# A change to a kernel

A Trainium2 kernel in Tile. Each change is traced through the code before it is run; then its result is given, and at the end why.

## The inputs

From the reference program:

~~~python
D_MODEL = 1024
BATCH = 1
SEQ = 2048
DEPTH = 1
DEC_BATCH = 1
DEC_SEQ = 32
PAST_LEN = 2048
CHUNK = 64
PAST_CHUNKS = 8
BAND = PAST_CHUNKS * CHUNK
W_LRU = D_MODEL // 2
LRU_BLOCKS = 8
LRU_BLOCK = W_LRU // LRU_BLOCKS
CONV_W = 4
RG_C = 8.0
HEAD_DIM = 64
W_ATT = D_MODEL // 2
N_HEADS = W_ATT // HEAD_DIM
MAX_REL = 256
PLE_DIM = 256
EPS = 1e-6
NEG = -1e30
IN_WIDTH = 2 * W_LRU + 4 * W_ATT
SPLITS = [W_LRU, 2 * W_LRU, 2 * W_LRU + W_ATT, 2 * W_LRU + 2 * W_ATT, 2 * W_LRU + 3 * W_ATT]
kernel_name = 'hybrid_rglru_chunkband_stream_step'
_drawn_inputs = setup_inputs
def setup_inputs(seed: int = 0) -> dict:
    key = jax.random.key(seed)
    ks = jax.random.split(key, 32)
    nrm = lambda k, s, sc: jax.random.normal(k, s, jnp.float32) * sc
    keep_s = min(BAND, PAST_LEN)
    u = jax.random.uniform(ks[20], (DEPTH, W_LRU), jnp.float32, 0.9, 0.999) ** (1.0 / RG_C)
    return {
        'x_prompt': nrm(ks[0], (BATCH, SEQ, D_MODEL), 1.0),
        'x_sample': nrm(ks[1], (DEC_BATCH, DEC_SEQ, D_MODEL), 1.0),
        'p_prompt': nrm(ks[2], (DEPTH, BATCH, SEQ, PLE_DIM), 1.0),
        'p_sample': nrm(ks[3], (DEPTH, DEC_BATCH, DEC_SEQ, PLE_DIM), 1.0),
        'cache_k': nrm(ks[4], (DEPTH, DEC_BATCH, keep_s, N_HEADS, HEAD_DIM), 1.0),
        'cache_v': nrm(ks[5], (DEPTH, DEC_BATCH, keep_s, N_HEADS, HEAD_DIM), 1.0),
        'state_conv': nrm(ks[6], (DEPTH, DEC_BATCH, CONV_W - 1, W_LRU), 1.0),
        'state_lru': nrm(ks[7], (DEPTH, DEC_BATCH, W_LRU), 0.5),
        'norm_g': 1.0 + nrm(ks[8], (DEPTH, D_MODEL), 0.01),
        'w_in': nrm(ks[9], (DEPTH, D_MODEL, IN_WIDTH), D_MODEL ** -0.5),
        'conv_w': nrm(ks[10], (DEPTH, CONV_W, W_LRU), CONV_W ** -0.5),
        'conv_b': nrm(ks[11], (DEPTH, W_LRU), 0.01),
        'gate_a_w': nrm(ks[12], (DEPTH, LRU_BLOCKS, LRU_BLOCK, LRU_BLOCK), LRU_BLOCK ** -0.5),
        'gate_a_b': nrm(ks[13], (DEPTH, W_LRU), 0.01),
        'gate_x_w': nrm(ks[14], (DEPTH, LRU_BLOCKS, LRU_BLOCK, LRU_BLOCK), LRU_BLOCK ** -0.5),
        'gate_x_b': nrm(ks[15], (DEPTH, W_LRU), 0.01),
        'lru_lambda': jnp.log(u / (1.0 - u)),
        'q_norm_g': 1.0 + nrm(ks[16], (DEPTH, HEAD_DIM), 0.01),
        'k_norm_g': 1.0 + nrm(ks[17], (DEPTH, HEAD_DIM), 0.01),
        'rel_bias': nrm(ks[18], (DEPTH, 2 * MAX_REL + 1, N_HEADS), 0.1),
        'w_out': nrm(ks[19], (DEPTH, W_LRU + W_ATT, D_MODEL), (W_LRU + W_ATT) ** -0.5),
        'ple_norm_g': 1.0 + nrm(ks[21], (DEPTH, D_MODEL), 0.01),
        'w_ple_gate': nrm(ks[22], (DEPTH, D_MODEL, D_MODEL), D_MODEL ** -0.5),
        'w_ple_proj': nrm(ks[23], (DEPTH, PLE_DIM, D_MODEL), PLE_DIM ** -0.5),
    }
def setup_inputs(seed=0):
    import zlib
    import numpy as np
    out = dict(_drawn_inputs(seed))
    spreads = {}
    factors = {'cache_k': 2.861,
     'norm_g': 5.959,
     'gate_a_b': 53.511,
     'gate_x_b': 34.258,
     'q_norm_g': 8.0,
     'k_norm_g': 5.711,
     'rel_bias': 8.0,
     'ple_norm_g': 64.0,
     'conv_b': 6.633}
    for name, (base, spread) in spreads.items():
        noise = np.random.default_rng([zlib.crc32(name.encode()), seed]).standard_normal(out[name].shape)
        drawn = base * np.exp(spread * noise) if base else spread * noise
        out[name] = __import__('jax').numpy.asarray(drawn.astype(out[name].dtype))
    for name, factor in factors.items():
        out[name] = (out[name] * factor).astype(out[name].dtype)
    return out
~~~

## The kernel

This version passes the check below. Parts that the changes do not touch are left out, as marked.

~~~python
import math
from contextlib import ExitStack, nullcontext
import concourse.bass as bass
import concourse.tile as tile
from concourse import mybir
from concourse._compat import with_exitstack
F32 = mybir.dt.float32
F16 = mybir.dt.float16
BF16 = mybir.dt.bfloat16
U32 = mybir.dt.uint32
AF = mybir.ActivationFunctionType
OP = mybir.AluOpType
AX = mybir.AxisListType
PSUM = bass.MemoryType.PSUM
DRAM = bass.MemoryType.DRAM
D = 1024
SEQ = 2048
NS = 32
NT = SEQ // 128
CW = 256
NCH = SEQ // CW
H = 8
HD = 64
EPS = 1e-6
EXPMASK = 0x7F800000
LN1024 = 10.0 * math.log(2.0)
SAMPLE = -1
LAG, SP = 5, 3
@with_exitstack
def hybrid_layer(
# ... lines 31 to 33 left out
    w_in, gate_a_w, gate_x_w, w_out, w_ple_gate, w_ple_proj,
    cols, gains, rel_bias,
    y_prompt, y_sample, out_pk, out_pv, out_sk, out_sv, out_small,
):
    nc = tc.nc
    def pool(name, bufs=1, space=None, stack=ctx, side="left"):
        kw = dict(name=name, bufs=bufs)
        if space is not DRAM:
            kw["side"] = side
        if space is not None:
            kw["space"] = space
        if space is not DRAM:
            kw["reuse_waits"] = "tile"
        return stack.enter_context(tc.tile_pool(**kw))
    cp = pool("const")
    dp = pool("dram", space=DRAM)
    sm = pool("small", bufs=2)
    col = cp.tile([128, 64], F32, name="col")
    nc.sync.dma_start(col, cols)
    gq_b = cp.tile([128, HD], F32, name="gq_b")
    gk_b = cp.tile([128, HD], F32, name="gk_b")
    G, PG, CWT, CB, BA, BX, LAM, SCV, SLR = 0, 8, 16, 32, 36, 40, 44, 48, 60
    def c1(name, n=1):
        return cp.tile([128, n], F32, name=name)
    pw = c1("pw", 8)
    nc.vector.memset(pw, -0.5)
    def floor2(dst, src):
        nc.vector.tensor_scalar(dst, src, 1e-30, None, op0=OP.max)
        nc.vector.tensor_scalar(dst.bitcast(U32), dst.bitcast(U32), EXPMASK, None, op0=OP.bitwise_and)
    ident, ones = cp.tile([128, 128], BF16, name="ident"), cp.tile([128, 128], BF16, name="ones")
    nc.vector.memset(ones, 1.0)
    nc.gpsimd.affine_select(out=ident, in_=ones, compare_op=OP.is_equal, fill=0.0, base=0, pattern=[[-1, 128]],
                            channel_multiplier=1)
    def all_max(dst, src, after=None):
        p2 = sm.tile([128, 1], F32, tag="p2", name="p2")
        floor2(p2, src)
        dg = sm.tile([128, 128], BF16, tag="dg", name="dg", bufs=1)
        nc.vector.tensor_scalar(dg, ident, p2, None, op0=OP.mult)
        ps = ps_m.tile([128, 128], F32, tag="m", name="psm")
        with tc.issue_after(after.ins) if after else nullcontext():
            nc.tensor.matmul(ps, lhsT=ones, rhs=dg, start=True, stop=True)
        nc.vector.tensor_reduce(dst, ps, axis=AX.X, op=OP.max)
    def rstd(dst, ssq, mul, add, n=1):
        R = dst.shape[0]
        nc.gpsimd.tensor_scalar(dst, ssq, mul, add, op0=OP.mult, op1=OP.add)
        nc.gpsimd.tensor_tensor(dst, dst, pw[:R, :n], op=OP.pow)
    def absmax(dst, src):
        nc.vector.tensor_reduce(dst, src, axis=AX.X if len(src.shape) == 2 else AX.XY, op=OP.max,
                                apply_absolute_value=True)
    cAf, cLf = c1("cAf", 2), c1("cLf", 2)
    gmax = c1("gmax", 2)
    gb = c1("gb", 2)
    mbL = c1("mbL", NCH + 1)
    u_q, u_k, u_v, u_g, u_pe, u_xl, u_gl = (c1(f"u{j}") for j in range(7))
    u_out, u_pg = ([c1(f"u{n}{j}") for j in range(2)] for n in ("o", "p"))
    e_q, e_k, ratC = (c1(f"e{j}") for j in range(3))
    scP, nscP, iscP, ratS, sS, mbS, mgq = (c1(f"s{j}") for j in range(7))
    gkq0, gkqP, gkS = (c1(f"gkq{j}", HD) for j in range(3))
    gqS = gkq0
    xT_s = cp.tile([128, 16, NS], F16, name="xT_s")
    hl_s = cp.tile([128, 2, 4, NS], F16, name="hl_s")
    def rows(i):
        return NS if i == SAMPLE else 128
    def spool(name, shape, dtype, sample):
        return [dp.tile(shape, dtype, name=f"{name}{t}") for t in range(NT)] + [dp.tile(sample, dtype, name=f"{name}s")]
# ... lines 99 to 101 left out
    hl_d = [dp.tile([128, 2, 4, 128], F16, name=f"hld{t}") for t in range(NT)]
    kc_d = [dp.tile([128, 2, 1024], F16, name=f"kcd{j}") for j in range(4)]
    bias_d = dp.tile([128, H, 640], F32, name="biasd")
    att_s = dp.tile([NS, 512], F32, name="attds")
    wo_d = [dp.tile([128, 8, 2, 512], F16, name=f"wod{j}") for j in range(2)]
    wg_d = [dp.tile([128, 8, 2, 512], F16, name=f"wgd{j}") for j in range(2)]
    we_d = dp.tile([128, 2, 2, 2, 512], F16, name="wed")
    def w_max(absums, after=None):
        m = sm.tile([128, 1], F32, tag="m", name="m")
        nc.vector.tensor_reduce(m, absums, axis=AX.X, op=OP.max)
        ma = sm.tile([128, 1], F32, tag="ma", name="ma")
        all_max(ma, m, after)
        return ma
    def w_factors(ma, gcol, gsrc, u, u_mul):
# ... lines 116 to 119 left out
        r = sm.tile([128, 1], F32, tag="r", name="r")
        nc.vector.reciprocal(r, ma)
        nc.vector.tensor_scalar(u, ma, u_mul / mul, None, op0=OP.mult)
        sg = sm.tile([128, 8], F32, tag="sg", name="sg")
# ... lines 124 to 128 left out
    def split(hi, lo, src, s, hi_eng="pool"):
        if hi_eng == "pool":
            nc.gpsimd.tensor_scalar(hi, src, s, 1.0, op0=OP.mult, op1=OP.mult)
        elif hi_eng == "act":
            nc.scalar.activation(hi, src, AF.Copy, scale=s)
        else:
            nc.vector.tensor_scalar(hi, src, s, None, op0=OP.mult)
        nc.vector.scalar_tensor_tensor(lo, src, s, hi, op0=OP.mult, op1=OP.subtract)
    def T(tag, shape, dtype, bufs, p):
        return p.tile(shape, dtype, tag=tag, name=tag, bufs=bufs)
    def bc(v, R, n=HD):
        return v.unsqueeze(2).to_broadcast([R, v.shape[-1], n])
    def heads(t, R):
        return t[:R].rearrange("p (h d) -> p h d", h=H)
    def gain(g, R):
        return g[:R].unsqueeze(1).to_broadcast([R, H, HD])
    def products(ps, R, l, r, first, last):
        for j, (a, e) in enumerate(((0, 0), (0, 1), (1, 0))):
            if R == NS:
                m = nc.tensor.matmul(ps[j * NS:(j + 1) * NS], lhsT=l(a), rhs=r(e), start=first, stop=last)
            else:
                m = nc.tensor.matmul(ps[:R], lhsT=l(a), rhs=r(e), start=first and j == 0, stop=last and j == 2)
        return m
    def sum3(z, ps):
        nc.scalar.activation(z[:NS], ps[:NS], AF.Copy)
        for j in range(1, 3):
            nc.vector.tensor_tensor(z[:NS], ps[j * NS:(j + 1) * NS], z[:NS], op=OP.add)
# ... lines 156 to 164 left out
    ps_x = pool("ps_x", bufs=3, space=PSUM, stack=esl)
# ... lines 166 to 171 left out
    def Tp(tag, shape, dtype=F32, bufs=1):
        return (pv if tag in ("t512", "vTo", "ga") else pr).tile(shape, dtype, tag=tag, name=tag, bufs=bufs)
    xraw, xTa, xT = {}, {}, {}
    def load_x(i):
        x = Tp("x", [128, D], F32, 1)
        nc.sync.dma_start(x[:rows(i)], x_sample[0] if i == SAMPLE else x_prompt[0, i * 128:(i + 1) * 128, :])
        xraw[i] = x
    def prep_x(i):
        R, x = rows(i), xraw.pop(i)
        xn = Tp("xn", [128, 2, D], F16)
        ssq = sm.tile([128, 1], F32, tag="ssq", name="ssq")
        nc.scalar.activation(xn[:R, 0], x[:R], AF.Square, scale=2.0 ** -8, accum_out=ssq[:R])
        rs = sm.tile([128, 1], F32, tag="rs", name="rs")
        rstd(rs[:R], ssq[:R], 2.0 ** -14, EPS * 2.0 ** -20)
        split(xn[:R, 0], xn[:R, 1], x[:R], rs[:R])
        if i == SAMPLE:
            t = xT_s
        else:
            if i % 2 == 0:
                xT[i // 2] = T("xT", [128, 2, 16, 128], F16, 2, xtp)
            t = xT[i // 2][:, i % 2]
        xTa[i] = t
        return nc.sync.dma_start_transpose(out=t, in_=xn[:R].rearrange("p a b -> p (a b)"))
    wA = {b: wp.tile([128, 8, 2, 512], F16, tag="w", name=f"wA{b}") for b in (1, 0, 2, 3)}
    wl = [wlp.tile([128, 8, 2, 512], F16, name=f"wl{j}") for j in range(2)]
    wA[4], wA[5] = wl
    uA = {0: u_q, 1: u_k, 2: u_v, 3: u_g, 4: u_xl, 5: u_gl}
    def load_w_in(b, sts):
        c0 = 1024 + b * 512 if b < 4 else (b - 4) * 512
        for j in range(4):
            d = nc.sync.dma_start(sts[j], w_in[0, j * 256:(j + 1) * 256, c0:c0 + 512].rearrange("(k p) n -> p k n", p=128))
        return d
    HACT = {1: (1, 3, 5, 7)}
    def prep_w_in(b, sts):
        a = sm.tile([128, 4], F32, tag="abs4", name="abs4")
        for j in range(4):
            junk = Tp("hlA", [128, D], BF16, 2)
            nc.scalar.activation(junk, sts[j].rearrange("p a b -> p (a b)"), AF.Abs, accum_out=a[:, j:j + 1])
        with tc.high_priority():
            ma = w_max(a)
            sg = w_factors(ma, 0, G, uA[b], 2.0 ** -10)
        w = wA[b]
        for k in range(8):
            split(w[:, k, 0], w[:, k, 1], sts[k // 2][:, k % 2], sg[:, k:k + 1],
                  "act" if k in HACT.get(b, (0, 4)) else "pool")
    pj, last_mm = {}, []
    def proj(i, b):
        R = rows(i)
        ps = ps_p.tile([128, 512], F32, tag="p", name="psp")
        for k in range(8):
            m = products(ps, R, lambda a: xTa[i][:, a * 8 + k, :R], lambda e: wA[b][:, k, e], k == 0, k == 7)
        last_mm[:] = [m]
        if i == SAMPLE:
            z = Tp("t512", [128, 512], F32, 2)
            sum3(z, ps)
            ps = z
        pj[i, b] = ps
        POST[b](i)
    def head_norm(ps, R, mul, add):
        sq = Tp("t512", [128, 512], F32, 2)
        nc.scalar.activation(sq[:R], ps[:R], AF.Square)
        ssq = sm.tile([128, H], F32, tag="ssqh", name="ssqh")
        nc.vector.tensor_reduce(ssq[:R], heads(sq, R), axis=AX.X, op=OP.add)
        f = sm.tile([128, H], F32, tag="fh", name="fh")
        rstd(f[:R], ssq[:R], mul, add[:R], H)
        return f
    def post_k(i):
# ... lines 239 to 242 left out
        if i == SAMPLE or i >= NT - 4:
            ko = Tp("t512", [128, 512], F32, 2)
            nc.gpsimd.tensor_tensor(heads(ko, R), heads(kf, R), gain(gk_b, R), op=OP.mult)
            nc.sync.dma_start(out_sk if i == SAMPLE else out_pk[(i - NT + 4) * 128:(i - NT + 5) * 128, :], ko[:R])
        nc.gpsimd.tensor_tensor(heads(kf, R), heads(kf, R), gain(gkS if i == SAMPLE else gkqP, R), op=OP.mult)
        kN = Tp("kN", [128, H, 2, HD], F16)
        nc.scalar.activation(kN[:R, :, 0], heads(kf, R), AF.Copy)
        nc.vector.tensor_tensor(kN[:R, :, 1], heads(kf, R), kN[:R, :, 0], op=OP.subtract)
        t = Tp("kTo", [128, H, 128], F16, 1)
        nc.sync.dma_start_transpose(out=t[:, :, :R], in_=kN[:R].rearrange("p a b d -> p (a b d)"))
        nc.sync.dma_start(kv_d[i][:, 0, :H * R].rearrange("p (h n) -> p h n", h=H), t[:, :, :R])
    def post_q(i):
# ... lines 255 to 258 left out
        if i == SAMPLE:
            nc.gpsimd.tensor_tensor(heads(qf, R), heads(qf, R), gain(gqS, R), op=OP.mult)
        qN = Tp("qN", [128, 2, 512], F16)
        nc.scalar.activation(qN[:R, 0], qf[:R], AF.Copy)
        nc.gpsimd.tensor_tensor(qN[:R, 1], qf[:R], qN[:R, 0], op=OP.subtract)
        t = Tp("qTo", [128, 8, 128], F16, 1)
        nc.sync.dma_start_transpose(out=t[:, :, :R], in_=qN[:R].rearrange("p a b -> p (a b)"))
        nc.sync.dma_start(q_d[i], t[:, :, :R])
    def post_v(i):
        R, ps = rows(i), pj.pop((i, 2))
        t = Tp("vTo", [128, 2, 512], F16, 2)
        nc.scalar.activation(t[:R, 0], ps[:R], AF.Copy, scale=2.0 ** -20)
        nc.vector.scalar_tensor_tensor(t[:R, 1], ps[:R], 2.0 ** -20, t[:R, 0], op0=OP.mult, op1=OP.subtract)
        if i == SAMPLE or i >= NT - 4:
            vo = Tp("t512", [128, 512], F32, 2)
            nc.scalar.activation(vo[:R], ps[:R], AF.Copy, scale=u_v[:R])
            nc.sync.dma_start(out_sv if i == SAMPLE else out_pv[(i - NT + 4) * 128:(i - NT + 5) * 128, :], vo[:R])
        nc.sync.dma_start(kv_d[i][:R, 1], t[:R].rearrange("p a b -> p (a b)"))
    def post_g(i):
        R, ps = rows(i), pj.pop((i, 3))
        sg = Tp("t512", [128, 512], F32, 2)
        nc.scalar.activation(sg[:R], ps[:R], AF.Sigmoid, scale=u_g[:R])
        t = Tp("ga", [128, 512], F32, 1)
        nc.vector.scalar_tensor_tensor(t[:R], ps[:R], u_g[:R], sg[:R], op0=OP.mult, op1=OP.mult)
        nc.sync.dma_start(ga_d[i], t[:R])
    POST = {0: post_q, 1: post_k, 2: post_v, 3: post_g}
    def stg_tile():
        return T("stg", [128, 2, 512], F32, 3, pr)
    def background():
        def load(src):
            st = stg_tile()
            nc.sync.dma_start(st, src)
            return st
        def cache(src, j):
            return src[0, 0, j * 256:(j + 1) * 256].rearrange("(t p) h d -> p t (h d)", p=128)
        def bound(src):
            m = sm.tile([128, 2], F32, tag="ckm", name="ckm")
            for j in range(2):
                st = load(cache(src, j))
                yield
                absmax(m[:, j:j + 1], st)
            nc.vector.tensor_tensor(m[:, 0:1], m[:, 0:1], m[:, 1:2], op=OP.max)
            a = sm.tile([128, 1], F32, tag="cka", name="cka")
            for _ in range(4):
                yield
            all_max(a, m[:, 0:1], last_mm[0])
            return a
        m = yield from bound(cache_k)
        absmax(mgq, gk_b)
        nc.vector.scalar_tensor_tensor(m, mgq, 8.0, m, op0=OP.mult, op1=OP.max)
        floor2(mbS, m)
        nc.vector.reciprocal(sS, mbS)
        nc.vector.tensor_scalar(sS, sS, 2.0 ** 14, None, op0=OP.mult)
        nc.vector.tensor_scalar(gkS, gk_b, sS, None, op0=OP.mult)
        absmax(mgq, gq_b)
        floor2(mgq, mgq)
        nc.vector.tensor_scalar(ratS, mbS, 2.0 ** -28, iscP, op0=OP.mult, op1=OP.mult)
        nc.vector.tensor_tensor(ratS, ratS, mgq, op=OP.mult)
        nc.vector.reciprocal(mgq, mgq)
        nc.vector.tensor_scalar(gqS, gq_b, mgq, 0.5, op0=OP.mult, op1=OP.mult)
        for j in range(2):
            st = load(cache(cache_k, j))
            yield
            for d in range(2):
                src = st[:, d].rearrange("p (h d) -> p h d", h=H)
                kN = Tp("kN", [128, H, 2, HD], F16)
                nc.scalar.activation(kN[:, :, 0], src, AF.Copy, scale=sS)
                nc.vector.scalar_tensor_tensor(kN[:, :, 1], src, sS, kN[:, :, 0], op0=OP.mult, op1=OP.subtract)
                t = Tp("kTo", [128, H, 128], F16, 1)
# ... lines 328 to 334 left out
        nc.vector.tensor_scalar(sV, sV, 2.0 ** 14, None, op0=OP.mult)
        nc.vector.reciprocal(ratC, u_v)
        nc.vector.tensor_scalar(ratC, ratC, mbV, 2.0 ** -34, op0=OP.mult, op1=OP.mult)
        for j in range(2):
            st = load(cache(cache_v, j))
            yield
            for d in range(2):
                t = Tp("vTo", [128, 2, 512], F16, 2)
                split(t[:, 0], t[:, 1], st[:, d], sV)
                nc.sync.dma_start(kc_d[2 * j + d][:, 1], t.rearrange("p a b -> p (a b)"))
                yield
        for h in range(H):
            bq = stg_tile().rearrange("p a b -> p (a b)")[:, :384]
            nc.sync.dma_start(bq, bass.AP(tensor=ext_d.tensor, offset=ext_d.offset + 511 * h, ap=[[1, 128], [1, 384]]))
            yield
            b = stg_tile().rearrange("p a b -> p (a b)")[:, :640]
            nc.gpsimd.tensor_scalar(b[:, 256:], bq[:, ::-1], iscP, 1.0, op0=OP.mult, op1=OP.mult)
            nc.scalar.activation(b[:, 0:256], b[:, 256:257].to_broadcast([128, 256]), AF.Copy)
            nc.gpsimd.memset(b[0:64, 576:640], -1e30)
            nc.gpsimd.memset(b[64:128, 0:64], -1e30)
            nc.sync.dma_start(bias_d[:, h], b)
        def block(src, dst, n):
            c = slice(n * 512, n * 512 + 512)
            return [(src[k * 256:(k + 1) * 256, c], dst[:, 2 * k:2 * k + 2], 2 * k) for k in range(4)]
        jobs = [(u_out[n], None, 0, 1.0, block(w_out[0], wo_d[n], n)) for n in range(2)]
        jobs += [(u_pg[n], 1, PG, 2.0 ** -11, block(w_ple_gate[0], wg_d[n], n)) for n in range(2)]
        jobs.append((u_pe, None, 0, 0.5, [(w_ple_proj[0, :, n * 512:(n + 1) * 512], we_d[:, n], 0) for n in range(2)]))
        for u, gcol, gsrc, um, parts in jobs:
            a = sm.tile([128, 4], F32, tag="absT", name="absT")
            def get(src):
                return load(src.rearrange("(k p) n -> p k n", p=128))
            nxt = get(parts[0][0])
            for j in range(len(parts)):
                st = nxt
                nxt = get(parts[(j + 1) % len(parts)][0])
                yield
                junk = Tp("hlA", [128, D], BF16, 2)
                nc.scalar.activation(junk, st.rearrange("p a b -> p (a b)"), AF.Abs, accum_out=a[:, j:j + 1])
            for _ in range(4):
                yield
# ... lines 375 to 377 left out
            for j, (_, dst, k0) in enumerate(parts):
                st = nxt
                if j + 1 < len(parts):
                    nxt = get(parts[j + 1][0])
                yield
                for k in range(2):
                    hl = Tp("hlA", [128, 2, 512], F16, 2)
                    s = sg[:, k0 + k:k0 + k + 1] if gcol is not None else sg[:, 0:1]
                    split(hl[:, 0], hl[:, 1], st[:, k], s)
                    nc.sync.dma_start(dst[:, k], hl)
    lt = []
    def TL(tag, shape, dtype=F32, bufs=1):
        return lt[0].tile(shape, dtype, tag=tag, name=tag, bufs=bufs)
    def TC(name, shape, dtype=F32):
        return lc.tile(shape, dtype, name=name)
    gw, gwl = (TC(n, [128, 2, 4, 128], F16) for n in ("gw", "gwl"))
    sx, bxs, cl, bnd, ug = TC("sx", [128, 4]), TC("bxs", [128, 4]), TC("cl", [128, 4]), TC("bnd", [128, 2, 4]), TC("ug", [128, 1])
    small = TC("small", [128, 32])
    def lru_factors():
        g4 = stg_tile()
        gf = g4.rearrange("p a (b c) -> p a b c", b=4)
        for o in range(2):
            for t, src in enumerate((gate_a_w, gate_x_w)):
                e = t if o == 0 else 1 - t
                for d in range(2):
                    nc.sync.dma_start(gf[d * 64:(d + 1) * 64, o, :, e * 64:(e + 1) * 64],
                                      bass.AP(tensor=src.tensor, offset=src.offset + o * 4096,
                                              ap=[[64, 64], [8192, 4], [1, 64]]))
        xb, bd, sp_q, sp_p = (TC(n, [128, 4]) for n in ("xb", "bd", "spq", "spp"))
        nc.vector.tensor_reduce(xb, col[:, SCV:SCV + 12].rearrange("p (g k) -> p g k", k=3), axis=AX.X, op=OP.max,
                                apply_absolute_value=True)
        nc.vector.tensor_scalar(bd, xb, 0.0, 2.0 ** 35, op0=OP.mult, op1=OP.add)
        nc.vector.tensor_scalar(bd, bd, u_xl, None, op0=OP.mult)
        nc.vector.tensor_tensor(xb, xb, bd, op=OP.max)
        nc.vector.tensor_reduce(bd, col[:, CWT:CWT + 16].rearrange("p (k g) -> p g k", k=4), axis=AX.X, op=OP.add,
                                apply_absolute_value=True)
        nc.vector.tensor_tensor(bd, bd, xb, op=OP.mult)
        nc.vector.scalar_tensor_tensor(xb, col[:, CB:CB + 4], -1.0, col[:, CB:CB + 4], op0=OP.mult, op1=OP.max)
        nc.vector.tensor_tensor(bd, bd, xb, op=OP.add)
        floor2(bd, bd)
        nc.vector.reciprocal(sx, bd)
        nc.vector.tensor_scalar(sx, sx, 2.0 ** 14, None, op0=OP.mult)
        for o in range(2):
            for d in range(2):
                nc.scalar.activation(bnd[d * 64:(d + 1) * 64, o], bd[o * 64:(o + 1) * 64], AF.Copy)
            nc.scalar.activation(bxs[o * 64:(o + 1) * 64], col[(1 - o) * 64:(2 - o) * 64, BX:BX + 4], AF.Copy)
            nc.vector.tensor_tensor(gf[:, o], gf[:, o], bnd[:, o].unsqueeze(2).to_broadcast([128, 4, 128]), op=OP.mult)
        gm = sm.tile([128, 1], F32, tag="mm", name="gm")
        absmax(gm, g4)
        ga_ = sm.tile([128, 1], F32, tag="mma", name="gma")
        all_max(ga_, gm, last_mm[0])
        nc.vector.tensor_scalar(ug, ga_, 2.0 ** -28, None, op0=OP.mult)
        gs = sm.tile([128, 1], F32, tag="ms", name="gs")
        nc.vector.reciprocal(gs, ga_)
        nc.vector.tensor_scalar(gs, gs, 2.0 ** 14, None, op0=OP.mult)
        split(gw, gwl, gf, gs)
        lam = col[:, LAM:LAM + 4]
        sp_y, sp_z = xb, bd
        nc.vector.scalar_tensor_tensor(sp_y, lam, -1.0, lam, op0=OP.mult, op1=OP.max)
        nc.scalar.activation(sp_y, sp_y, AF.Exp, scale=-1.0)
        nc.vector.tensor_scalar(sp_z, sp_y, 2.0, None, op0=OP.add)
        nc.vector.reciprocal(sp_z, sp_z)
        nc.vector.tensor_tensor(sp_z, sp_z, sp_y, op=OP.mult)
        nc.vector.tensor_tensor(sp_q, sp_z, sp_z, op=OP.mult)
        nc.vector.memset(sp_p, 1.0 / 19.0)
        for j in range(8, -1, -1):
            nc.vector.tensor_tensor(sp_p, sp_p, sp_q, op=OP.mult)
            nc.vector.tensor_scalar(sp_p, sp_p, 1.0 / (2 * j + 1), None, op0=OP.add)
        nc.vector.tensor_tensor(sp_p, sp_p, sp_z, op=OP.mult)
        nc.vector.tensor_scalar(sp_y, lam, -1.0, 0.0, op0=OP.mult, op1=OP.max)
        nc.vector.scalar_tensor_tensor(sp_p, sp_p, 2.0, sp_y, op0=OP.mult, op1=OP.add)
        nc.vector.tensor_scalar(cl, sp_p, -8.0, None, op0=OP.mult)
    C, hist, xs_l, hlast = {}, {}, {}, {}
    def bc4(a, n):
        return a.unsqueeze(2).to_broadcast([128, 4, n])
    def width(c):
        return NS if c == SAMPLE else CW
    def l_proj(c, g):
        n = width(c)
        pt = ps_x.tile([128, 2, CW], F32, tag="x", name="psx")
        for j in range(2):
            i = 0
            for k in range(8):
                for a, e in ((0, 0), (0, 1), (1, 0)):
                    if c == SAMPLE:
                        rhs, o = xT_s[:, e * 8 + k], pt[:, j, :n]
                    else:
                        rhs = xT[c][:, :, e * 8 + k, :]
                        o = pt[:, j].rearrange("p (a b) -> p a b", a=2)
                    m = nc.tensor.matmul(o, lhsT=wl[j][:, k, a, g * 128:(g + 1) * 128], rhs=rhs, start=i == 0, stop=i == 23)
                    i += 1
        last_mm[:] = [m]
        if g == 0:
            b = "s" if c == SAMPLE else ""
            C[c] = {k: TL(k + b, [128, 4, n if b else CW], F32, nb) for k, nb in (("i4", 1 if b else 2), ("sl4", 1 if b else 2))}
        xl = TL("xl", [128, CW + 3])
        if c == 0:
            nc.vector.memset(xl[:, 0:3], 0.0)
        elif c == SAMPLE:
            nc.vector.tensor_copy(xl[:, 0:3], col[:, SCV + 3 * g:SCV + 3 * g + 3])
        else:
            nc.vector.tensor_copy(xl[:, 0:3], hist[g])
        nc.scalar.activation(xl[:, 3:3 + n], pt[:, 0, :n], AF.Copy, scale=u_xl)
        z = C[c]["sl4"][:, g, :n]
        nc.vector.tensor_scalar(z, pt[:, 1, :n], u_gl, None, op0=OP.mult)
        hb = small[:, (16 if c == SAMPLE else 0) + 3 * g:][:, :3] if c in (SAMPLE, NCH - 1) else \
            sm.tile([128, 3], F32, tag=f"hist{g}", name=f"hist{g}")
        nc.vector.tensor_copy(hb, xl[:, n:n + 3])
        if c != SAMPLE:
            hist[g] = hb
        xc = C[c]["i4"][:, g, :n]
        nc.gpsimd.tensor_scalar(xc, xl[:, 0:n], col[:, CWT + g:CWT + g + 1], col[:, CB + g:CB + g + 1],
                                op0=OP.mult, op1=OP.add)
        for k in range(1, 4):
            nc.vector.scalar_tensor_tensor(xc, xl[:, k:k + n], col[:, CWT + 4 * k + g:CWT + 4 * k + g + 1],
                                           xc, op0=OP.mult, op1=OP.add)
    def l_split(c, g):
        n = width(c)
        xc = C[c]["i4"][:, g, :n]
        X = TL("X", [128, 2, CW], F16, 2)
        for o in range(2):
            q, w = slice(o * 64, o * 64 + 64), slice((1 - o) * 64, (2 - o) * 64)
            nc.scalar.activation(X[q, o, :n], xc[q], AF.Copy, scale=sx[q, g:g + 1])
            nc.vector.scalar_tensor_tensor(X[w, o, :n], xc[q], sx[q, g:g + 1], X[q, o, :n], op0=OP.mult,
                                           op1=OP.subtract)
        xs_l[c, g] = X
    def l_gates(c, g):
        n = width(c)
        if g == 0:
            b = "s" if c == SAMPLE else ""
            for k in ("r4", "th4", "sq4"):
                C[c][k] = TL(k + b, [128, 4, n if b else CW])
        r, xc, i = (C[c][k][:, g, :n] for k in ("r4", "i4", "th4"))
        l_split(c, g)
        X = xs_l.pop((c, g))
        pt = ps_g.tile([128, 2, CW], F32, tag="g", name="psg")
        with tc.issue_after(last_mm[0].ins):
            for o in range(2):
                for w in (gw, gwl):
                    nc.tensor.matmul(pt[:, o, :n], lhsT=w[:, o, g], rhs=X[:, o, :n], start=w is gw, stop=w is gwl)
        for o in range(2):
            q, w = slice(o * 64, o * 64 + 64), slice((1 - o) * 64, (2 - o) * 64)
            nc.scalar.activation(r[q], pt[q, o, :n], AF.Sigmoid, scale=ug[q], bias=col[q, BA + g:BA + g + 1])
            nc.scalar.activation(i[q], pt[w, o, :n], AF.Sigmoid, scale=ug[w], bias=bxs[w, g:g + 1])
        nc.gpsimd.tensor_tensor(xc, i, xc, op=OP.mult)
    def l_tail(c):
        n, t = width(c), C[c]
        r, u, th, z, sq = (t[k][:, :, :n] for k in ("r4", "i4", "th4", "sl4", "sq4"))
        nc.vector.tensor_tensor(r, r, bc4(cl, n), op=OP.mult)
        nc.scalar.activation(th, r, AF.Tanh, scale=-1.0)
        nc.scalar.activation(r, r, AF.Exp)
        nc.gpsimd.tensor_tensor(sq, r, r, op=OP.mult)
        nc.vector.scalar_tensor_tensor(th, sq, 1.0, th, op0=OP.add, op1=OP.mult)
        nc.scalar.activation(th, th, AF.Sqrt)
        nc.scalar.activation(sq, z, AF.Sigmoid)
        nc.vector.tensor_tensor(th, th, u, op=OP.mult)
        nc.gpsimd.tensor_tensor(z, z, sq, op=OP.mult)
        for g in range(4):
            init = 0.0 if c == 0 else col[:, SLR + g:SLR + g + 1] if c == SAMPLE else hlast[g]
            h = t["i4"][:, g, :n]
            nc.vector.tensor_tensor_scan(h, t["r4"][:, g, :n], th[:, g], init, op0=OP.mult, op1=OP.add)
            if c != SAMPLE:
                hlast[g] = h[:, n - 1:n]
            if c in (SAMPLE, NCH - 1):
                o = (28 if c == SAMPLE else 12) + g
                nc.vector.tensor_copy(small[:, o:o + 1], h[:, n - 1:n])
        nc.vector.tensor_tensor(z, t["i4"][:, :, :n], z, op=OP.mult)
        t["mm"] = sm.tile([128, 1], F32, tag="mm", name="mm")
        absmax(t["mm"], z)
    def l_halves(c):
        n, t = width(c), C.pop(c)
        m, mb = t["sl4"][:, :, :n], mbL[:, c % (NCH + 1):][:, :1]
        all_max(mb, t["mm"], last_mm[0])
        s = sm.tile([128, 1], F32, tag="ms", name="ms")
        nc.vector.reciprocal(s, mb)
        nc.vector.tensor_scalar(s, s, 2.0 ** 14, None, op0=OP.mult)
        if c == SAMPLE:
            split(hl_s[:, 0], hl_s[:, 1], m, s)
            return
        hl = TL("hl", [128, 2, 2, 4, 128], F16)
        m = m.rearrange("p g (t w) -> p t g w", t=2)
        for j in range(2):
            split(hl[:, j, 0], hl[:, j, 1], m[:, j], s)
            nc.sync.dma_start(hl_d[2 * c + j], hl[:, j])
    def l_steps(c):
        for g in range(5):
            if g < 4:
                l_proj(c, g)
            yield
            if g:
                l_gates(c, g - 1)
            yield
        yield
        l_tail(c)
        for _ in range(7):
            yield
        l_halves(c)
        yield
    def run(*gens):
        for g in gens:
            for _ in g:
                pass
    def staging():
        return [T("stw", [128, 2, 512], F32, 8, st0) for _ in range(4)]
    def norm_eps(u, e, m):
        nc.vector.tensor_tensor(e, u, u, op=OP.mult)
        nc.vector.reciprocal(e, e)
        nc.vector.tensor_scalar(e, e, EPS * m, None, op0=OP.mult)
    load_x(0)
    stg = {1: staging()}
    load_w_in(1, stg[1])
    nc.sync.dma_start(gq_b, bass.AP(tensor=gains.tensor, offset=gains.offset, ap=[[0, 128], [1, HD]]))
    nc.sync.dma_start(gk_b, bass.AP(tensor=gains.tensor, offset=gains.offset + HD, ap=[[0, 128], [1, HD]]))
    with tc.issue_after(prep_x(0).ins):
        load_x(1)
        stg[0] = staging()
        load_w_in(0, stg[0])
    prep_w_in(1, stg[1])
    ext = T("stw", [128, 2, 512], F32, 8, st0).rearrange("p a b -> p (a b)")[:H, :511]
    nc.sync.dma_start(ext[:, 0:384], rel_bias[:, 129:513])
    nc.vector.tensor_copy(ext[:, 384:511], ext[:, 383:384].to_broadcast([H, 127]))
    ext_d = dp.tile([H, 511], F32, name="ext_d")
    nc.sync.dma_start(ext_d, ext)
    nc.vector.tensor_tensor(gkq0, gq_b, gk_b, op=OP.mult)
    absmax(mgq, gkq0)
    mbP = c1("mbP")
    floor2(mbP, mgq)
    nc.vector.tensor_scalar(scP, mbP, 2.0 ** -26, None, op0=OP.mult)
    nc.vector.tensor_scalar(nscP, mbP, -(2.0 ** -26), None, op0=OP.mult)
    nc.vector.reciprocal(iscP, mbP)
    nc.vector.tensor_scalar(gkqP, gkq0, iscP, 2.0 ** 11, op0=OP.mult, op1=OP.mult)
    nc.vector.tensor_scalar(iscP, iscP, 2.0 ** 26, None, op0=OP.mult)
    norm_eps(u_k, e_k, 1.0)
    later = wl[1].rearrange("p k a n -> p (k a n)").bitcast(F32).rearrange("p (j k n) -> p j k n", j=4, k=2)
    stg[2] = [later[:, j] for j in range(4)]
    load_w_in(2, stg[2])
    proj(0, 1)
    prep_x(1)
    load_x(2)
    prep_w_in(0, stg[0])
    norm_eps(u_q, e_q, 2.0 ** -24)
    proj(1, 1)
    stg[4] = staging()
    load_w_in(4, stg[4])
    proj(0, 0)
    proj(1, 0)
    prep_x(2)
    load_x(3)
    prep_w_in(2, stg[2])
    proj(2, 1)
    stg[5] = staging()
    load_w_in(5, stg[5])
    proj(0, 2)
    proj(2, 0)
    prep_x(3)
    prep_w_in(4, stg[4])
    proj(1, 2)
    proj(2, 2)
    stg[3] = staging()
    load_w_in(3, stg[3])
    prep_w_in(5, stg[5])
    proj(3, 1)
    lru_factors()
    es_lt = es0.pop_all()
    proj(3, 0)
    prep_w_in(3, stg[3])
    es_lt.close()
    lt.append(pool("lt", stack=esl))
    ls = l_steps(0)
    for i, b in ((3, 2), (0, 3), (1, 3), (2, 3), (3, 3)):
        next(ls)
        proj(i, b)
        next(ls)
    lp = None
    bg = background()
    def x_pair(n, c):
        if n == 1:
            load_x(2 * c)
        elif n == 4:
            prep_x(2 * c)
            load_x(2 * c + 1)
        elif n == 6:
            prep_x(2 * c + 1)
# ... lines 661 to 663 left out
    prep_x(5)
    lss = l_steps(SAMPLE)
    for c in range(2, NCH - 2):
        steps = [(i, b) for i in (2 * c, 2 * c + 1) for b in (1, 0, 2, 3)]
        lp, ls = ls, l_steps(c - 1)
        for n, (i, b) in enumerate(steps):
            next(ls, None)
            proj(i, b)
            next(ls, None)
            next(lp, None)
            if c == 2:
                next(lp, None)
            next(bg, None)
            next(bg, None)
            if c == SP and n == 0:
                load_x(SAMPLE)
                prep_x(SAMPLE)
            if c == SP and 4 <= n < 8:
                proj(SAMPLE, (1, 0, 2, 3)[n - 4])
            if c == SP + 1:
                next(lss, None)
                next(lss, None)
            x_pair(n, c + 1)
    c = NCH - 2
    def dense(lp, ls, steps):
        for t in steps:
            next(ls, None)
            if t is not None:
                proj(*t)
            next(ls, None)
            next(lp, None)
    lp, ls = ls, l_steps(c - 1)
    dense(lp, ls, ((12, 1), (12, 0), (13, 1), (13, 0)))
    for _ in bg:
        pass
    for _ in lss:
        pass
    load_x(2 * c + 2)
    prep_x(2 * c + 2)
    load_x(2 * c + 3)
    prep_x(2 * c + 3)
    for g in (lp, ls):
        next(g, None)
        next(g, None)
    lp, ls = ls, l_steps(c)
    dense(lp, ls, ((12, 2), None, (13, 2), None, (14, 1)))
    lp2, lp, ls = lp, ls, l_steps(c + 1)
    next(lp)
    next(lp)
    dense(lp2, ls, (None, (14, 0), None, (15, 1), None))
    run(lp2)
    next(ls)
    next(ls)
    proj(15, 0)
    run(lp)
    for j in range(2):
        nc.vector.tensor_scalar(cAf[:, j:j + 1], u_v, u_out[j], 2.0 ** 6, op0=OP.mult, op1=OP.mult)
        nc.vector.tensor_scalar(cLf[:, j:j + 1], u_out[j], 2.0 ** -14, None, op0=OP.mult)
    def load_w(src, name):
        t = wp.tile([128, 8, 2, 512], F16, tag="w", name=name)
        for k in range(0, 8, 2):
            nc.sync.dma_start(t[:, k:k + 2], src[:, k:k + 2])
        return t
    esp.close()
    proj(14, 2)
    proj(15, 2)
    run(ls)
    nc.sync.dma_start(out_small, small)
    esl.close()
    rest = [(12, 3), (13, 3), (14, 3), (15, 3)]
    bp = pool("bias")
    at = pool("at")
    ch = pool("ch")
    ao = pool("ao")
    ps_s = pool("ps_s", bufs=2, space=PSUM)
    ps_o = pool("ps_o", bufs=1, space=PSUM)
    units, acc, sums = {}, {}, {}
    kv, qT, sgT = {}, {}, {}
    def load_kv(key):
        t = kv[key] = T("kv", [128, 2, 1024], F16, 6, at)
        src = kc_d[key[1]] if isinstance(key, tuple) else kv_d[key]
        if key == SAMPLE:
            nc.sync.dma_start(t[:, 0, :H * NS], src[:, 0, :H * NS])
            nc.sync.dma_start(t[:NS, 1], src[:NS, 1])
        else:
            nc.sync.dma_start(t, src)
    def k_of(key):
        return kv[key][:, 0, :H * (NS if key == SAMPLE else 128)].rearrange("p (h n) -> p h n", h=H)
    def v_of(key):
        return kv[key][:, 1].rearrange("p (e n) -> p e n", e=2)
    def load_q(i):
        t = T("qT", [128, 2, 8, 128], F16, 2, at)
        for r in range(2):
            if i == SAMPLE:
                for e in range(2):
                    nc.sync.dma_start(t[r * 64:(r + 1) * 64, e, :, :NS], q_d[i][e * 64:(e + 1) * 64])
            else:
                nc.sync.dma_start(t[r * 64:(r + 1) * 64], q_d[i].rearrange("(e d) j n -> d e j n", e=2))
        qT[i] = t
    def load_sg(i):
        sgT[i] = T("ga", [128, 512], F32, 1, ao)
        nc.sync.dma_start(sgT[i][:rows(i)], ga_d[i])
# ... lines 766 to 772 left out
    def keys_of(i):
        if i == SAMPLE:
            return [(("c", j), 128) for j in range(4)] + [(SAMPLE, NS)]
        return [(j, 128) for j in range(max(0, i - 4), i + 1)]
    def s_bias(u):
        S = T("S", [128, 640], F32, 3, ch)
        for j in range(4):
            nc.sync.dma_start(S[j * NS:(j + 1) * NS, :512 + NS], bias_d[:NS, 2 * j + u, :512 + NS])
        return S
    def unit_heads(i):
        m = {SAMPLE: 4, 1: 2}.get(i, 1)
        return [tuple(u + p + 2 * j for j in range(m)) for u in range(0, H, 2 * m) for p in range(2)]
    def unit_parts(i, u):
        hs, W = unit_heads(i)[u], 128 * (min(i, 4) + 1)
        if i == SAMPLE:
            return [(h, NS, slice(j * NS, (j + 1) * NS), 0) for j, h in enumerate(hs)], 512 + NS, 640
        return [(h, 128, slice(0, 128), j * W) for j, h in enumerate(hs)], W, W * len(hs)
    def u_scores(i, u):
        ks = keys_of(i)
        ps = ps_s.tile([128, 640], F32, tag="s", name="pss")
        q = qT[i]
        parts, W, WP = unit_parts(i, u)
        for together in [parts] if i == SAMPLE else [[p] for p in parts]:
            for j, (key, n) in enumerate(ks):
                k = k_of(key)
                for a in range(2):
                    for h, R, rw, c0 in together:
                        c = slice(c0 + j * 128, c0 + j * 128 + n)
                        last_mm[0] = nc.tensor.matmul(ps[rw, c], lhsT=q[:, h % 2, a * 4 + h // 2, :R], rhs=k[:, h, :n],
                                         start=a == 0, stop=a == 1)
        m = 1 if i == SAMPLE else len(parts)
        mx = sm.tile([128, m], F32, tag=f"mx{m}", name="mx", bufs=3)
        if i == SAMPLE:
            S = biasS[u]
            nc.vector.scalar_tensor_tensor(S[:, :W], ps[:, :W], ratS, S[:, :W], op0=OP.mult, op1=OP.add)
            nc.vector.tensor_reduce(mx, S[:, :W], axis=AX.X, op=OP.max)
        else:
            S = T("S", [128, 640], F32, 3, ch)
            for j, (h, _, _, c0) in enumerate(parts):
                nc.vector.tensor_tensor_reduce(out=S[:, c0:c0 + W], in0=ps[:, c0:c0 + W], in1=bias[:, h, 640 - W:],
                                               op0=OP.add, op1=OP.max, scale=1.0, scalar=-3e38, accum_out=mx[:, j:j + 1])
        nb = sm.tile([128, m], F32, tag=f"nb{m}", name="nb", bufs=3)
        nc.vector.tensor_scalar(nb, mx, nscP, LN1024, op0=OP.mult, op1=OP.add)
        for j in range(m):
            e, c0 = (u, 0) if i == SAMPLE else parts[j][0::3]
            nc.scalar.activation(S[:, c0:c0 + W], S[:, c0:c0 + W], AF.Exp, bias=nb[:, j:j + 1], scale=scP,
                                 accum_out=sums[i][:, e:e + 1])
        units[i, u] = S
    def u_split(i, u):
        P = units[i, u]
        parts, W, WP = unit_parts(i, u)
        W = W if i == SAMPLE else WP
        hl = T("Phl", [128, 1280], F16, 3, ch)
        v = hl[:, :2 * WP].rearrange("p (a b) -> p a b", a=2)
        if W < WP:
            nc.gpsimd.memset(v[:, :, W:], 0.0)
        if u % 2:
            nc.gpsimd.tensor_scalar(v[:, 0, :W], P[:, :W], 1.0, 1.0, op0=OP.mult, op1=OP.mult)
        else:
            nc.scalar.activation(v[:, 0, :W], P[:, :W], AF.Copy)
# ... lines 833 to 836 left out
    def u_pv(i, u):
        t, ks = units.pop((i, u)), keys_of(i)
        nk = len(ks)
        parts, _, WP = unit_parts(i, u)
        if u == 0:
            acc[i] = ps_o.tile([128, 512], F32, tag="o", name="pso")
            if i == SAMPLE:
                acc["cache"] = ps.tile([128, 512], F32, tag="o", name="psc")
# ... lines 845 to 855 left out
    def halves(src, R, mb, tag, W, p, bufs):
        m = sm.tile([128, 1], F32, tag="hm", name="hm")
        absmax(m[:R], src[:R])
        floor2(mb[:R], m[:R])
        r = sm.tile([128, 1], F32, tag="hr", name="hr")
        nc.vector.reciprocal(r[:R], mb[:R])
        nc.vector.tensor_scalar(r[:R], r[:R], 2.0 ** 14, None, op0=OP.mult)
        n = T(f"{tag}n", [128, 2 * W], F16, 1, p)
        split(n[:R, :W], n[:R, W:], src[:R], r[:R])
        t = T(f"{tag}T", [128, W // 64, 128], F16, bufs, p)
        nc.sync.dma_start_transpose(out=t[:, :, :R], in_=n[:R])
        return t
    S = {}
    def a_out(i):
        R, o = rows(i), acc.pop(i)
        f = sm.tile([128, H], F32, tag="fo", name="fo")
# ... lines 872 to 876 left out
            nc.vector.scalar_tensor_tensor(a2, acc.pop("cache")[:, :2 * HD], ratC, a2, op0=OP.mult, op1=OP.add)
# ... lines 878 to 886 left out
        mb = sm.tile([128, 1], F32, tag="amb", name="amb", bufs=4)
        S[i] = {"A": halves(at_, R, mb, "A", 512, ao, 2), "mb": mb}
    def o_load(i):
# ... lines 890 to 900 left out
        mb = sm.tile([128, 1], F32, tag="pmb", name="pmb")
        s["pT"] = halves(p, R, mb, "p", 256, ot, 2)
        cP = sm.tile([128, 1], F32, tag="cP", name="cP", bufs=3)
        nc.vector.tensor_scalar(cP[:R], mb[:R], u_pe[:R], 2.0 ** -14, op0=OP.mult, op1=OP.mult)
        s["cP"] = cP
    def o_out(i):
# ... lines 907 to 909 left out
        cA = sm.tile([128, 2, 2], F32, tag="cA", name="cA")
# ... lines 911 to 913 left out
        for j in (1, 0):
            for half in range(2):
                w = wO[f"o{half}"]
                c = slice(half * 512, half * 512 + 512)
                pt = ps.tile([128, 512], F32, tag="o", name="psu")
# ... lines 919 to 926 left out
                if half == 1 and j == 0:
                    hn = T("hn", [128, 2, D], F16, 1, ot)
                    ssq = sm.tile([128, 1], F32, tag="ssq", name="ssq")
                    nc.scalar.activation(hn[:R, 0], h[:R], AF.Square, scale=2.0 ** -8, accum_out=ssq[:R])
                    rs = sm.tile([128, 1], F32, tag="rs", name="rs")
# ... lines 932 to 937 left out
    def o_gate(i):
        R, s = rows(i), S.pop(("o", i))
        end = i == SAMPLE
        for c0, W in ((0, 512), (512, 512)):
            half, c, o = c0 // 512, slice(c0, c0 + W), slice(c0 % 512, c0 % 512 + W)
            pg = ps.tile([128, 512], F32, tag="o", name="psg")
            pp = ps.tile([128, 512], F32, tag="o", name="pse")
# ... lines 945 to 978 left out
    slots = [(i, u) for i in range(NT) for u in range(len(unit_heads(i)))]
    pv_q, prev_u, fl = [], None, None
    def flush_pv(n):
        i, u = pv_q.pop(0)
        u_pv(i, u)
        if u + 1 == len(unit_heads(i)):
            a_out(i)
            done.append(n)
            if i != SAMPLE:
                load_sg(order[i + 1])
    load_sg(0)
    for n, (i, u) in enumerate(slots):
        nu = len(unit_heads(i))
        if u == 0:
            sums[i] = sm.tile([128, H], F32, tag="sums", name="sums")
# ... lines 994 to 1004 left out
        elif fl is None:
# ... lines 1006 to 1011 left out
            wE = wgp.tile([128, 2, 2, 2, 512], F16, name="wE")
# ... lines 1013 to 1036 left out
    sums[SAMPLE] = sm.tile([128, H], F32, tag="sums", name="sums")
    for _ in range(4):
# ... lines 1039 to 1043 left out
    for _ in range(4):
# ... lines 1045 to 1047 left out
    for _ in fl:
# ... lines 1049 to 1051 left out
    def cols(a, n):
        return np.ascontiguousarray(np.asarray(a).reshape(n, -1, 128).transpose(2, 0, 1).reshape(128, -1))
# ... lines 1054 to 1064 left out
_OUTS = [(1, 2048, 1024), (1, 32, 1024), (512, 512), (512, 512), (32, 512), (32, 512), (128, 32)]
def kernel(**inputs):
# ... lines 1067 to 1073 left out
    for name, a in _layout(inputs).items():
        arrays[f"in_{name}_dram"] = a
        args.append(nc.dram_tensor(f"in_{name}_dram", a.shape, _mybir.dt.from_np(a.dtype), kind="ExternalInput").ap())
    for i, shape in enumerate(_OUTS):
        args.append(nc.dram_tensor(f"out_{i}_dram", shape, _mybir.dt.float32, kind="ExternalOutput").ap())
# ... lines 1079 to 1081 left out
    yp, ys, pk, pv, sk, sv, small = (r.results[0][f"out_{i}_dram"] for i in range(len(_OUTS)))
    def conv(c0):
        return _np.ascontiguousarray(small[:, c0:c0 + 12].reshape(128, 4, 3).transpose(2, 1, 0).reshape(1, 1, 3, 512))
    def lru(c0):
        return _np.ascontiguousarray(small[:, c0:c0 + 4].T.reshape(1, 1, 512))
# ... lines 1087 to 1089 left out
~~~

## The check

Each version is built for the chip and then run in the instruction-level simulator with its race detector on. The run must end, and the outputs must be finite and agree with the reference within bounds. A version can fail by a data race, a semaphore race, a deadlock, NaN or inf, wrong values, a read of memory that it has not written, or a refusal by the build. The simulator fills memory that was never written with NaN and refuses most reads of bytes that still belong to an earlier tile. Tile gives a tile its slot at its first write; tiles of one tag take their slots in the order in which the code first writes them, while other ready work may be reordered; a deadlock over slots is found when the kernel is built. The race detector takes semaphore waits and drains, with what follows from them, as order. Queue order serves between TensorE's matmuls and transposes, except in the row-tile case below; on another engine it does not order a compute instruction's write after an earlier compute instruction's read, whatever the distance. It also counts as data races, when nothing orders them, two engines on one PSUM bank and 32-partition quadrant, reads included; two matmuls from different row tiles of one tiling mode into one bank and quadrant; and two Pool instructions in which different Q7 cores both read or both write the same 16 partitions, the cores being counted from each operand's start partition. A wait on an engine's compute instruction covers its earlier compute instructions. Most reads of SBUF or PSUM bytes last written under another tensor's name are refused, padding included.

## Change 1, to the kernel above

~~~diff
--- before.py
+++ after.py
@@ -52,6 +52,8 @@
     nc.sync.dma_start(col, cols)
     gq_b = cp.tile([128, HD], F32, name="gq_b")
     gk_b = cp.tile([128, HD], F32, name="gk_b")
+    nc.sync.dma_start(gq_b, bass.AP(tensor=gains.tensor, offset=gains.offset, ap=[[0, 128], [1, HD]]))
+    nc.sync.dma_start(gk_b, bass.AP(tensor=gains.tensor, offset=gains.offset + HD, ap=[[0, 128], [1, HD]]))
     G, PG, CWT, CB, BA, BX, LAM, SCV, SLR = 0, 8, 16, 32, 36, 40, 44, 48, 60
     def c1(name, n=1):
         return cp.tile([128, n], F32, name=name)
@@ -294,7 +296,8 @@
         def bound(src):
             m = sm.tile([128, 2], F32, tag="ckm", name="ckm")
             for j in range(2):
-                st = load(cache(src, j))
+                with tc.issue_after(last_w.ins):
+                    st = load(cache(src, j))
                 yield
                 absmax(m[:, j:j + 1], st)
             nc.vector.tensor_tensor(m[:, 0:1], m[:, 0:1], m[:, 1:2], op=OP.max)
@@ -479,7 +482,7 @@
             nc.vector.tensor_copy(xl[:, 0:3], hist[g])
         nc.scalar.activation(xl[:, 3:3 + n], pt[:, 0, :n], AF.Copy, scale=u_xl)
         z = C[c]["sl4"][:, g, :n]
-        nc.vector.tensor_scalar(z, pt[:, 1, :n], u_gl, None, op0=OP.mult)
+        nc.scalar.activation(z, pt[:, 1, :n], AF.Copy, scale=u_gl)
         hb = small[:, (16 if c == SAMPLE else 0) + 3 * g:][:, :3] if c in (SAMPLE, NCH - 1) else \
             sm.tile([128, 3], F32, tag=f"hist{g}", name=f"hist{g}")
         nc.vector.tensor_copy(hb, xl[:, n:n + 3])
@@ -491,10 +494,11 @@
         for k in range(1, 4):
             nc.vector.scalar_tensor_tensor(xc, xl[:, k:k + n], col[:, CWT + 4 * k + g:CWT + 4 * k + g + 1],
                                            xc, op0=OP.mult, op1=OP.add)
+        l_split(c, g)
     def l_split(c, g):
         n = width(c)
         xc = C[c]["i4"][:, g, :n]
-        X = TL("X", [128, 2, CW], F16, 2)
+        X = TL("X", [128, 2, CW], F16, 3)
         for o in range(2):
             q, w = slice(o * 64, o * 64 + 64), slice((1 - o) * 64, (2 - o) * 64)
             nc.scalar.activation(X[q, o, :n], xc[q], AF.Copy, scale=sx[q, g:g + 1])
@@ -508,7 +512,6 @@
             for k in ("r4", "th4", "sq4"):
                 C[c][k] = TL(k + b, [128, 4, n if b else CW])
         r, xc, i = (C[c][k][:, g, :n] for k in ("r4", "i4", "th4"))
-        l_split(c, g)
         X = xs_l.pop((c, g))
         pt = ps_g.tile([128, 2, CW], F32, tag="g", name="psg")
         with tc.issue_after(last_mm[0].ins):
@@ -525,8 +528,8 @@
         r, u, th, z, sq = (t[k][:, :, :n] for k in ("r4", "i4", "th4", "sl4", "sq4"))
         nc.vector.tensor_tensor(r, r, bc4(cl, n), op=OP.mult)
         nc.scalar.activation(th, r, AF.Tanh, scale=-1.0)
+        nc.scalar.activation(sq, r, AF.Exp, scale=2.0)
         nc.scalar.activation(r, r, AF.Exp)
-        nc.gpsimd.tensor_tensor(sq, r, r, op=OP.mult)
         nc.vector.scalar_tensor_tensor(th, sq, 1.0, th, op0=OP.add, op1=OP.mult)
         nc.scalar.activation(th, th, AF.Sqrt)
         nc.scalar.activation(sq, z, AF.Sigmoid)
@@ -558,7 +561,7 @@
         m = m.rearrange("p g (t w) -> p t g w", t=2)
         for j in range(2):
             split(hl[:, j, 0], hl[:, j, 1], m[:, j], s)
-            nc.sync.dma_start(hl_d[2 * c + j], hl[:, j])
+            (nc.scalar if c == NCH - 1 else nc.sync).dma_start(hl_d[2 * c + j], hl[:, j])
     def l_steps(c):
         for g in range(5):
             if g < 4:
@@ -586,12 +589,13 @@
     load_x(0)
     stg = {1: staging()}
     load_w_in(1, stg[1])
-    nc.sync.dma_start(gq_b, bass.AP(tensor=gains.tensor, offset=gains.offset, ap=[[0, 128], [1, HD]]))
-    nc.sync.dma_start(gk_b, bass.AP(tensor=gains.tensor, offset=gains.offset + HD, ap=[[0, 128], [1, HD]]))
     with tc.issue_after(prep_x(0).ins):
         load_x(1)
         stg[0] = staging()
         load_w_in(0, stg[0])
+        later = wl[1].rearrange("p k a n -> p (k a n)").bitcast(F32).rearrange("p (j k n) -> p j k n", j=4, k=2)
+        stg[2] = [later[:, j] for j in range(4)]
+        load_w_in(2, stg[2])
     prep_w_in(1, stg[1])
     ext = T("stw", [128, 2, 512], F32, 8, st0).rearrange("p a b -> p (a b)")[:H, :511]
     nc.sync.dma_start(ext[:, 0:384], rel_bias[:, 129:513])
@@ -608,9 +612,6 @@
     nc.vector.tensor_scalar(gkqP, gkq0, iscP, 2.0 ** 11, op0=OP.mult, op1=OP.mult)
     nc.vector.tensor_scalar(iscP, iscP, 2.0 ** 26, None, op0=OP.mult)
     norm_eps(u_k, e_k, 1.0)
-    later = wl[1].rearrange("p k a n -> p (k a n)").bitcast(F32).rearrange("p (j k n) -> p j k n", j=4, k=2)
-    stg[2] = [later[:, j] for j in range(4)]
-    load_w_in(2, stg[2])
     proj(0, 1)
     prep_x(1)
     load_x(2)
@@ -634,10 +635,11 @@
     proj(1, 2)
     proj(2, 2)
     stg[3] = staging()
-    load_w_in(3, stg[3])
+    last_w = load_w_in(3, stg[3])
     prep_w_in(5, stg[5])
     proj(3, 1)
-    lru_factors()
+    with tc.issue_after(last_w.ins):
+        lru_factors()
     es_lt = es0.pop_all()
     proj(3, 0)
     prep_w_in(3, stg[3])
@@ -673,8 +675,8 @@
             next(lp, None)
             if c == 2:
                 next(lp, None)
-            next(bg, None)
-            next(bg, None)
+            for _ in range(3):
+                next(bg, None)
             if c == SP and n == 0:
                 load_x(SAMPLE)
                 prep_x(SAMPLE)
@@ -706,19 +708,15 @@
         next(g, None)
         next(g, None)
     lp, ls = ls, l_steps(c)
-    dense(lp, ls, ((12, 2), None, (13, 2), None, (14, 1)))
+    dense(lp, ls, ((12, 2), None, (14, 1), (14, 0), None))
     lp2, lp, ls = lp, ls, l_steps(c + 1)
     next(lp)
     next(lp)
-    dense(lp2, ls, (None, (14, 0), None, (15, 1), None))
+    dense(lp2, ls, ((15, 1), None, (15, 0), None, (13, 2)))
     run(lp2)
     next(ls)
     next(ls)
-    proj(15, 0)
     run(lp)
-    for j in range(2):
-        nc.vector.tensor_scalar(cAf[:, j:j + 1], u_v, u_out[j], 2.0 ** 6, op0=OP.mult, op1=OP.mult)
-        nc.vector.tensor_scalar(cLf[:, j:j + 1], u_out[j], 2.0 ** -14, None, op0=OP.mult)
     def load_w(src, name):
         t = wp.tile([128, 8, 2, 512], F16, tag="w", name=name)
         for k in range(0, 8, 2):
@@ -727,10 +725,11 @@
     esp.close()
     proj(14, 2)
     proj(15, 2)
+    proj(12, 3)
     run(ls)
-    nc.sync.dma_start(out_small, small)
+    nc.scalar.dma_start(out_small, small)
     esl.close()
-    rest = [(12, 3), (13, 3), (14, 3), (15, 3)]
+    rest = [(13, 3), (14, 3), (15, 3)]
     bp = pool("bias")
     at = pool("at")
     ch = pool("ch")
~~~

### Trace

**Step 1. The diff, hunk by hunk.**
- a: the loads of `gq_b` and `gk_b` from `gains` move to the top, on the SP queue.
- b: `bound` wraps its `load` in `tc.issue_after(last_w.ins)`; tag "stg", 3 slots.
- c: `z` (tile `sl4`) comes from a ScalarE Copy of `pt[:, 1, :n]` in PSUM, instead of VectorE.
- d: `l_split(c, g)` moves from `l_gates` to the end of `l_proj`; tag "X" goes from 2 to 3 slots.
- e: `sq` is `Exp` with `scale=2.0` on `r`, before `r` is overwritten; the Pool square goes.
- f: the last chunk's `hl_d` stores go to the ACT queue.
- g: the load into `wl[1]` viewed as `later` (`stg[2]`) moves up, inside `issue_after(prep_x(0).ins)`.
- h: `last_w = load_w_in(3, ...)`; `lru_factors()` runs under `issue_after(last_w.ins)`.
- i: `background` advances 3 times a step instead of 2.
- j: the tail projections are reordered; the loop writing `cAf` and `cLf` is deleted.
- k: `proj(12, 3)` is called early and leaves `rest`; `out_small` is stored from ACT.

**Step 2. Gains (a).** Are the bytes written before use? `gq_b` and `gk_b` are const tiles allocated in the two lines above. The first reader is `nc.vector.tensor_tensor(gkq0, gq_b, gk_b, ...)`, later in code. The source is an input. Tile orders the readers on the DMA.

**Step 3. `last_w` (b, h).** Is the name bound when the generator reads it? `load_w_in` ends in `return d`, the fourth DMA of the block. The assignment stands before `bg = background()`, whose body starts only at the first `next(bg)`. The closure finds it. The edges bind only SP instructions traced after `last_w`, so they point backwards in code. `lru_factors` writes its gate blocks into one stg tile; the edge from an older DMA cannot depend on it. No cycle follows.

**Step 4. `z` on ScalarE (c).** ScalarE may read fp32 PSUM and write fp32 SBUF, and `u_gl` is a [128,1] scale. The Trainium skill lets ScalarE read PSUM at any dtype. The neighbouring activation reads `pt[:, 0, :n]` on the same engine, so this bank loses one cross-engine pairing. Values are the same product.

**Step 5. `l_split` (d).** Does it see the right `xc`? It follows the three conv additions in `l_proj`. The overwrite `nc.gpsimd.tensor_tensor(xc, i, xc, ...)` stands in `l_gates`, later, so X still holds the convolved value. `sx` is written by `lru_factors()` before `l_steps(0)` begins.

Slots: for one generator, trip 1 makes X0; trip 3 makes X1, and trip 4 pops X0; trip 9 projects nothing and trip 10 pops X3. At most two are live. At c = 4, `lss` runs beside `ls = l_steps(3)`: `ls` projects (2 + 1 live), gates (1 + 1), then `lss` projects (1 + 2) and gates. The peak is 3, equal to the slots. The fourth write waits for gate matmuls already traced, and their `issue_after` names an earlier matmul. The question of a slot cycle closes on that count.

SBUF growth is 2·256·2 = 1024 bytes a partition; the total cannot be formed.

**Step 6. Exp (e).** `r` holds log a; before, exp(r)·exp(r); now exp(2r). They are equal up to rounding. `sq` is written from `r` before `nc.scalar.activation(r, r, AF.Exp)` overwrites it, both on ScalarE; Tile tracks that write-after-read. `sq4` is written whole over `:n` and read over `:n`.

**Step 7. Queues and early load (f, g, k).** The ACT-queue stores are plain copies; each reads `hl` or `small` after its writers by Tile's tracking. No transpose moves to another stream. For `later`, `wl[1]` has no earlier tenant in its own slot; its next writer is `prep_w_in(5, ...)`, traced after `prep_w_in(2, ...)` has read the staging. Order holds, and the shape [128, 4, 2, 512] fp32 is 16 KiB, as [128, 8, 2, 512] fp16 is.

**Step 8. Background pace (i).** Does going faster break a name? Its products (`gkS`, `gqS`, `ratS`) are only made earlier; `for _ in bg` still drains it. Slots of "stg" hold at most the current and the next tile in the job loops. Nothing fails here.

**Step 9. Tail order (j, k).** The list of projections over i = 12 to 15: (12,1), (12,0), (13,1), (13,0), (12,2), (14,1), (14,0), (15,1), (15,0), (13,2), (14,2), (15,2), (12,3), then `rest` of three. All sixteen occur once. The two `dense` calls still have five entries each, so `ls`, `lp` and `lp2` get the same trips and the bare `next(lp)` calls are as far along as before. How `rest` is taken from is left out.

**Step 10. The deleted factor loop (j).** Who writes `cAf` and `cLf` now? They are allocated by `cAf, cLf = c1("cAf", 2), c1("cLf", 2)`. The printed writers were `nc.vector.tensor_scalar(cAf[:, j:j + 1], u_v, u_out[j], 2.0 ** 6, ...)` and the matching `cLf` line. Both are gone, and no hunk adds another; the hunk line offsets add up (+2 before this hunk, −2 after), so no addition stands elsewhere.

Is there a reader? The tile `cA = sm.tile([128, 2, 2], ...)` in `o_out` is filled on lines left out. Its shape fits two kinds (attention, LRU) by two output halves. `cAf` and `cLf` are each [128, 2], and carry `u_v·u_out[j]` and `u_out[j]`: the dequantising factors of the output projection, with `mb` and `mbL` remaining per tile. No other printed line applies `u_out`. So the reader is almost surely those hidden lines, which the change does not touch. They would then read const tiles that nothing has written.

If they did not read them, the loop would have been dead code and its removal harmless. Without seeing the lines this remains, but is improbable.

**Step 11. Weighing.** Hunks a to i and k close on the counts above. The deletion in j leaves `cAf` and `cLf` without a writer on every schedule. The first `o_out` would read never-written bytes. The forecast is a read of unwritten memory.

Verdict before the run: it reads memory that it has not written, or goes out of bounds (chance of passing: 7 in 100).

### Result

The version deadlocked.

~~~text
DeadlockException: Deadlock detected!
Tile sl4_6166 (needed by I-6170, InstActivation from kernel.py::485) is waiting for a slot of tag 'sl4' (without tag= or offset=, a tile's tag is its name) of pool 'lt' (bufs=2); all of that tag's slots are held by sl4_5194, sl4_5717.
Tile dg_6570 (needed by I-6571, InstTensorScalarPtr from kernel.py::73) is waiting for a slot of tag 'dg' (without tag= or offset=, a tile's tag is its name) of pool 'small' (bufs=1); all of that tag's slots are held by dg_6490.
Tile psx_6414 (needed by I-6415, InstMatmult from kernel.py::470) is waiting for a slot of tag 'x' of pool 'ps_x' (bufs=3); all of that tag's slots are held by psx_6116, psx_6225, psx_6301.
Tile ga_7149 (needed by I-7150, InstDMACopy from kernel.py::764) is waiting for a slot of tag 'ga' (without tag= or offset=, a tile's tag is its name) of pool 'ao' (bufs=1); all of that tag's slots are held by ga_6740.
Tile g1_6976 (needed by I-6977, InstDMACopy from kernel.py::723) is waiting for a slot of tag 'w' of pool 'wbig' (bufs=4); all of that tag's slots are held by g0_6971, o0_6735, o1_6854, wA3_238.
If the tiles on a line above must be live at the same time, raise bufs= for their tag or give some of them another tag.
  line 1078, in kernel: with _tile.TileContext(nc, schedule_with_timeline_sim=True) as tc:
~~~

## Trying a fix

Tag `x`: `psx_6414`, the psum of `l_proj(7, 3)`, waits on its three predecessors. `psx_6116` stays until `z` (I-6170) writes `sl4_6166`, chunk 7's. Both `sl4` slots hold chunks 5 and 6; chunk 5's is freed by `l_halves(5)`, in trip 19, the second `dense`'s fourth step. Its `all_max` owns `dg_6490` and issues after `last_mm[0]`. Change 1 made that entry `None`, so `last_mm` is `psx_6414`'s own last matmul: a cycle. The `dg_6570`, `ga` and `w` lines likely follow. Before, `proj(15, 1)` stood there. A projection must return to step four; swapping the last two entries keeps two `sl4` slots and the anchoring. Separately, step 10's deletion leaves `cAf` and `cLf` without a printed writer; a left-out reader is likely, so those writes return.

~~~diff
--- before.py
+++ after.py
@@ -713,9 +713,12 @@
     next(lp)
     next(lp)
-    dense(lp2, ls, ((15, 1), None, (15, 0), None, (13, 2)))
+    dense(lp2, ls, ((15, 1), None, (15, 0), (13, 2), None))
     run(lp2)
     next(ls)
     next(ls)
     run(lp)
+    for j in range(2):
+        nc.vector.tensor_scalar(cAf[:, j:j + 1], u_v, u_out[j], 2.0 ** 6, op0=OP.mult, op1=OP.mult)
+        nc.vector.tensor_scalar(cLf[:, j:j + 1], u_out[j], 2.0 ** -14, None, op0=OP.mult)
     def load_w(src, name):
         t = wp.tile([128, 8, 2, 512], F16, tag="w", name=name)
~~~

`l_halves(5)` now issues after `proj(13, 2)`, whose operands and psum do not need chunk 7's `sl4`. That releases `sl4_5194`, then `psx_6116`, then `psx_6414`. All sixteen tail projections still occur once, with five entries still in the patched `dense`, and no tile is added. The restored writes reuse existing const tiles. The risk left is a fault hidden until now, such as the left-out use of the shorter `rest` or a slot of tag `X`. Chance of passing: 83 in 100.

The patched version passed the check.

The run confirms that the build now orders and that the check passes; nothing was run on a chip. The patch cures the deadlock and gives up two parts of the change: the position of `(13, 2)` and the deletion of the `cAf` and `cLf` loop. "A projection must return to step four" is too strong: by the printed code, running `lp2` out before chunk 7 is traced would break the cycle too. Restoring `cAf` and `cLf` rests on a guess at left-out readers; no run tested it alone.

## Why change 1 failed

An `issue_after` edge is safe only if the matmul it names can run without a slot that the dependent code frees. The rule follows from `all_max`, the slot counts and the message. Before the change three chunks were live as well, but the fourth entry, `(15, 1)`, set `last_mm[0]` in `proj`; that matmul takes its psum from `ps_p`, not `ps_x`, so it could go first.

On a chip. The build stops while the instructions are being ordered, so no program exists and nothing reaches a chip.

The trace in hindsight. Step 9 missed the cause. Its counts hold: the two changed `dense` calls "still have five entries each" and the generators get the same trips. But it did not ask which matmul `last_mm[0]` names when `l_halves(5)` runs, nor how many chunks hold `sl4`. The lines `last_mm[:] = [m]` in `proj` and `l_proj`, `nb` of 2 for `sl4` and `bufs=3` on `ps_x` would have shown the cycle.

Step 3 ("they point backwards in code", "No cycle follows") and step 5 (an edge that names "an earlier matmul") use a test that is too weak: an older instruction can wait for a slot that only newer code frees. At their own places no run reported a fault.

Step 10's suspicion, the missing writers of `cAf` and `cLf`, was never run alone: the build stopped first, and the patched version restores both lines. Step 11's forecast, a read of unwritten memory, was wrong: it did not weigh a stop in the build.

To carry over. When code is reordered around a mutable anchor such as `last_mm`, recompute at each affected `issue_after` which instruction it names, and follow that instruction's slot waits back: if they reach a tile that only the dependent code frees, the build cannot order the two. Equal trip counts do not settle it.
